# A change to a kernel

A Trainium2 kernel in Tile. Each change is traced through the code before it is run; then its result is given, and at the end why.

## The inputs

From the reference program:

~~~python
D_MODEL = 1024
BATCH = 1
SEQ = 512
DEPTH = 1
SSD_EXPAND = 2
D_INNER = SSD_EXPAND * D_MODEL
SSD_HEAD_DIM = 64
SSD_HEADS = D_INNER // SSD_HEAD_DIM
SSD_GROUPS = 8
SSD_STATE = 128
SSD_CONV = 5
SSD_CHUNK = 128
CONV_DIM = D_INNER + 2 * SSD_GROUPS * SSD_STATE
ATTN_HEAD_DIM = 64
ATTN_Q_HEADS = D_MODEL // ATTN_HEAD_DIM
ATTN_KV_HEADS = 4
ATTN_WIDTH = ATTN_Q_HEADS * ATTN_HEAD_DIM
KV_WIDTH = ATTN_KV_HEADS * ATTN_HEAD_DIM
WINDOW = 128
BLOCK = 128
N_BUCKETS = 32
MAX_DISTANCE = 128
D_FF = 4 * D_MODEL
EPS = 1e-6
IN_SPLITS = (D_INNER, CONV_DIM, 2 * SSD_HEADS, ATTN_WIDTH, KV_WIDTH, KV_WIDTH, 2 * D_MODEL)
N_IN = sum(IN_SPLITS)
kernel_name = 'hybrid_ssd_swa_encoder'
_drawn_inputs = setup_inputs
def setup_inputs(seed: int = 0) -> dict:
    key = jax.random.key(seed)
    ks = jax.random.split(key, 24)
    f32 = jnp.float32
    nrm = lambda k, shape, s: jax.random.normal(k, shape, f32) * s
    gain = lambda k, shape: 1.0 + 0.05 * jax.random.normal(k, shape, f32)
    dt0 = jnp.exp(jax.random.uniform(ks[10], (DEPTH, 2, SSD_HEADS), f32, math.log(1e-3), math.log(1e-1)))
    return {
        'x': jax.random.normal(ks[0], (BATCH, SEQ, D_MODEL), f32),
        'pre_mix_norm': gain(ks[1], (DEPTH, D_MODEL)),
        'w_in': nrm(ks[2], (DEPTH, D_MODEL, N_IN), D_MODEL ** -0.5),
        'b_gate': nrm(ks[3], (DEPTH, 2 * D_MODEL), 0.1),
        'conv_w': nrm(ks[4], (DEPTH, SSD_CONV, 1, CONV_DIM), SSD_CONV ** -0.5),
        'conv_b': nrm(ks[5], (DEPTH, CONV_DIM), 0.02),
        'dt_bias': dt0 + jnp.log(-jnp.expm1(-dt0)),
        'a_log': jnp.log(jax.random.uniform(ks[6], (DEPTH, 2, SSD_HEADS), f32, 1.0, 16.0)),
        'd_skip': gain(ks[7], (DEPTH, SSD_HEADS)),
        'ssd_norm': gain(ks[8], (DEPTH, D_INNER)),
        'w_ssd_out': nrm(ks[9], (DEPTH, D_INNER, D_MODEL), D_INNER ** -0.5),
        'attn_sink': nrm(ks[11], (DEPTH, ATTN_Q_HEADS), 0.5),
        'rel_bias_table': nrm(ks[12], (N_BUCKETS, ATTN_Q_HEADS), 0.5),
        'w_attn_out': nrm(ks[13], (DEPTH, ATTN_WIDTH, D_MODEL), ATTN_WIDTH ** -0.5),
        'w_o': nrm(ks[14], (DEPTH, D_MODEL, D_MODEL), D_MODEL ** -0.5),
        'post_mix_norm': gain(ks[15], (DEPTH, D_MODEL)),
        'pre_mlp_norm': gain(ks[16], (DEPTH, D_MODEL)),
        'w_mlp_in': nrm(ks[17], (DEPTH, D_MODEL, D_FF), D_MODEL ** -0.5),
        'w_mlp_out': nrm(ks[18], (DEPTH, D_FF, D_MODEL), D_FF ** -0.5),
        'post_mlp_norm': gain(ks[19], (DEPTH, D_MODEL)),
    }
def setup_inputs(seed=0):
    import zlib
    import numpy as np
    out = dict(_drawn_inputs(seed))
    spreads = {}
    factors = {'d_skip': 3.011, 'attn_sink': 8.0, 'conv_b': 2.76}
    for name, (base, spread) in spreads.items():
        noise = np.random.default_rng([zlib.crc32(name.encode()), seed]).standard_normal(out[name].shape)
        drawn = base * np.exp(spread * noise) if base else spread * noise
        out[name] = __import__('jax').numpy.asarray(drawn.astype(out[name].dtype))
    for name, factor in factors.items():
        out[name] = (out[name] * factor).astype(out[name].dtype)
    return out
~~~

## The kernel

This version passes the check below. Parts that the changes do not touch are left out, as marked.

~~~python
import math
from collections import deque
from contextlib import ExitStack
import numpy as np
import concourse.bass as bass
import concourse.tile as tile
from concourse import mybir
F32 = mybir.dt.float32
F32R = mybir.dt.float32r
U16 = mybir.dt.uint16
AF = mybir.ActivationFunctionType
ALU = mybir.AluOpType
AX = mybir.AxisListType
PSUM = bass.MemoryType.PSUM
DRAM = bass.MemoryType.DRAM
S, D = 512, 1024
NT = 4
EPS = 1e-6
NEG = -1.0e30
C_Z, C_X, C_B, C_C, C_DT = 0, 2048, 4096, 5120, 6144
C_Q, C_K, C_V, C_GS, C_GA = 6208, 7232, 7488, 7744, 8768
CHUNKS = (1, 0, 2, 3)
ORDER = "xxBCzz"
SLOTS, RAW, SPL, PP = 83, 3, 3, 3
LO = {n: [[(0, 256), (1, 256)], [(0, 256), (1, 256)]] for n in ("B11", "B21", "B22", "T1", "T2", "T3", "T4")}
LAST_LO = dict(LO, **{n: [LO[n][0], [(0, 512)]] for n in ('T1', 'T2', 'T3', 'T4')})
MIX_ORDER, MOST = (0, 4, 2, 6, 1, 5, 3, 7), 3
MIX_LO = {n: [[(0, 512)], [(0, 512)]] for n in LO}
SPLIT_Y = ((0, 5, 6), (5, 10, 4), (10, 14, 2))
Y_BANK = ["ps"] * 8
YLO = ["pppp"] * 8
MIX_FAR = (2,3,5,6,8,9,11,12)
MIX_LEAD = (('B11', 4), ('B21', 3), ('B22', 2), ('B12', 2))
PP_BANKS = {("o", "Z"), (3, "Z")}
PAIRS = (1, 0), (2, 3)
JOINED = (0, 3, 4, 5, 6, 7)
ALONE = (7,)
HALVES, HALF_PP, FLIP1, HALF_LO = 4, 3, 1, "pppp"
FAR, AHEAD = (2,3,5,6,8,9,11,12,), 5
BACK = 3
IN_BANK = range(8)
END, END_BANK = 256, "ps"
SHARED = ((3, 2, 1), (4, 3, 1))
CLOSING = ("S4", 0), ("S3", 0), ("S4", 1), ("A22", 0), ("S3", 1), ("A22", 1)
PIECES = 3
WARM = 8
V_CHUNKS = ((0, 2), (2, 5), (5, 8))
W_CHUNKS = ((0, 1), (1, 2), (2, 3), (3, 5), (5, 8))
PLAIN, SCALE_AT, RAW_Q = 1, 3.5, 2
COLD = 5000.0
# ... lines 51 to 57 stand in the diff
def buckets():
    rel = np.arange(512) - 255
    bucket = np.searchsorted(np.array(BUCKET_STARTS), np.abs(rel), side="right")
    return np.where(rel > 0, bucket + 16, bucket), np.abs(rel) > 128
def packed(given):
    rows = lambda n: given[n].reshape(-1, 128)
    xt, wv = given["x"][0].T.reshape(8, 128, 512), np.concatenate(
        [given["w_in"][0][:, c:c + n].reshape(8, 128, n) for c, n in ((C_V, 256), (C_DT, 64))], axis=2)
    piece = lambda k0, k1: wv[k0:k1].transpose(1, 0, 2).reshape(128, -1)
    cv = np.concatenate([rows(n) for n in ("conv_w", "conv_b", "b_gate", "ssd_norm", "pre_mlp_norm")]).T
    row = np.concatenate([given[n].reshape(-1) for n in ("dt_bias", "a_log", "attn_sink", "d_skip")])
    bucket, far = buckets()
    bias = np.ascontiguousarray(given["rel_bias_table"][bucket].T)
    bias[:, far] = NEG
    blocks = lambda a: np.ascontiguousarray(a.reshape(-1, 8, 128, a.shape[1] // 128, 128).transpose(3, 0, 2, 1, 4))
    w_in = given["w_in"][0]
    mats = {"w_in": np.concatenate([w_in[:, :C_DT], w_in[:, C_Q:]], axis=1)}
    mats.update({n: given[n][0] for n in ("w_attn_out", "w_ssd_out", "w_mlp_in")})
    first = np.concatenate([rows("pre_mix_norm").T, piece(0, 1)], axis=1)
    wv = np.concatenate([a.reshape(-1) for a in (first, *(piece(*c) for c in W_CHUNKS[1:]))])
    return {**{n + "_b": blocks(a) for n, a in mats.items()}, "cv": np.ascontiguousarray(cv), "row": row, "bias": bias,
            "xt": np.ascontiguousarray(xt), "wv": wv}
class Slots:
    def __init__(self, pool, n, tags):
        self.pool, self.free, self.slot, self.n, self.tags = pool, deque(range(n)), {}, 0, tags
    def get(self, name, shape=(128, 512), dtype=F32):
        s = self.free.popleft()
        self.n += 1
        t = self.pool.tile(list(shape), dtype, tag=f"s{s}", name=f"{name}_{self.n}", bufs=1)
        self.tags[t.tensor.name] = f"s{s}", 1
        self.slot[id(t)] = (s, t)
        return t
    def put(self, *tiles):
        for t in tiles:
            self.free.append(self.slot.pop(id(t))[0])
class Planner:
# ... lines 94 to 96 left out
    def __init__(self, instructions, tags):
        names = {"PE": "PE", "DVE": "DVE", "Activation": "ACT", "Pool": "POOL", "SP": "SP"}
        self.ins = [i for i in instructions if type(i).__name__ != "BassTilePoolBoundary"]
        self.eng = [names[str(i.engine).split(".")[-1]] for i in self.ins]
# ... lines 101 to 106 left out
        for n, k in enumerate(self.kind):
            if k is None:
                continue
            if k[1] and last == n0:
                self.runs[-1].append(n)
            elif k[1]:
                self.runs.append([n])
            n0 = n
            last = n if k[1] else None
        for run in self.runs:
            needed = set().union(*(self.pre[n] for n in run)) - set(run)
            self.awaited.update((n, needed) for n in run)
    def matmul_kind(self, n):
        i = self.ins[n]
        outs, ins = self.operands(i.outs), self.operands(i.ins)
        return ins[0].dtype == F32R, i.tile_size[1] == 64 and outs[0].ap[0][1] == 64
    @staticmethod
    def change(a, b):
        t = 0 if a is None or a[1] == b[1] else 190 if b[1] else 147
        return t + (87 if a is not None and b[0] and not a[0] else 0)
    def next_matmul(self, some, ready, done, t, kind):
        now = sorted(n for n in some if ready[n] <= t)
        now = [n for n in now if all(done[m] <= t for m in self.awaited.get(n, ()))] or now
        first = now[0]
        if kind is None or self.kind[first] == kind:
            return first
        same = [n for n in now if self.kind[n] == kind]
        if not kind[0]:
            other = [n for n in now if not self.kind[n][0]]
            return (same or other or now)[0]
        return same[0] if same and min(ready[n] for n in now if self.kind[n] != kind) > t - self.HOLD else first
    @staticmethod
    def operands(aps):
        return [b for a in aps if (b := getattr(a, "bass_ap", None)) is not None]
    @staticmethod
    def region(ap):
        dims = [list(d) for d in ap.ap]
        step = dims[0][0]
        if step == 0 or ap.tensor.name.startswith(("csT", "csE", "rrow", "srow")):
            lo = ap.offset
            hi = lo + sum(s * (n - 1) for s, n in dims)
# ... lines 148 to 153 stand in the diff
                a = at[0] if s == 1 else at[0] - n + 1
                return p0, p0 + dims[0][1], ((1 << n) - 1) << a
            if s in (1, -1) and len(at) == 1:
                at = [at[0] + s * k for k in range(n)]
        m = 0
        for a in at:
            m |= 1 << a
        return p0, p0 + dims[0][1], m
    def depend(self):
        self.pre = [set() for _ in self.ins]
        live, users, ring, seen, first, base, after = {}, {}, {}, {}, {}, {}, {}
        self.turn = [set() for _ in self.ins]
        for n, i in enumerate(self.ins):
            for write, aps in ((False, i.ins), (True, i.outs)):
                for ap in self.operands(aps):
                    name = ap.tensor.name
                    if name.startswith(("in_", "out_")):
                        continue
                    if name not in users:
                        users[name], live[name] = set(), []
                        if name in self.tags:
                            tag, bufs = self.tags[name]
                            held = ring.setdefault(tag, [])
                            held.append(name)
                            if len(held) > 1:
                                after[name] = first[held[-2]]
                            first[name] = n
                            if len(held) > bufs:
                                base[name] = users[held[-1 - bufs]]
                                live.pop(held[-1 - bufs])
                    key = (name, ap.offset, tuple(map(tuple, ap.ap)))
                    if key not in seen:
                        seen[key] = self.region(ap)
                    p0, p1, m = seen[key]
                    kept = []
                    psum = name.startswith(("ps_", "pp_"))
                    for u, w, q0, q1, k in live[name]:
                        hit = q0 < p1 and p0 < q1 and k & m
                        if u != n and (hit and (w or write) or psum):
                            self.pre[n].add(u)
                        if not (u != n and (psum or write and hit and p0 <= q0 and q1 <= p1 and k & ~m == 0)):
                            kept.append((u, w, q0, q1, k))
# ... lines 196 to 199 left out
                    kept.append((n, write, p0, p1, m))
                    live[name] = kept
                    users[name].add(n)
        self.post, self.next = [[] for _ in self.ins], [[] for _ in self.ins]
        for n, p in enumerate(self.pre):
# ... lines 205 to 207 left out
            for u in p:
                self.post[u].append(n)
            for u in self.turn[n]:
                self.next[u].append(n)
    def duration(self, n):
# ... lines 213 to 218 left out
        if e == "PE":
            w = size(outs[0])
            if ins[0].dtype == F32R:
# ... lines 222 to 239 left out
        if outs[0].dtype == U16:
# ... lines 241 to 249 left out
        at, t = {}, 0.0
# ... lines 251 to 266 left out
    def plan(self, wait=0.3):
# ... lines 268 to 273 left out
        for n, k in enumerate(left):
            if not k:
                avail[self.eng[n]].append(n)
        free = dict.fromkeys(self.OVERLAP, 0.0)
        port = {"DVE": 0.0, "POOL": 0.0}
        queue, kind, landed = 0.0, None, deque([0.0] * 8)
        order = {e: [] for e in self.OVERLAP}
        for _ in self.ins:
# ... lines 282 to 297 left out
            order[e].append(n)
# ... lines 299 to 303 left out
            if e == "SP" or "DMA" in type(self.ins[n]).__name__:
                aps = self.operands(self.ins[n].outs)
                size = (2 if aps[0].dtype == U16 else 4) * math.prod(d[1] for d in aps[0].ap)
# ... lines 307 to 309 left out
                landed.append(end)
# ... lines 311 to 323 left out
            for s in self.post[n]:
# ... lines 325 to 327 left out
                if not left[s]:
                    avail[self.eng[s]].append(s)
            for s in self.next[n]:
                ready[s] = max(ready[s], t)
                left[s] -= 1
                if not left[s]:
                    avail[self.eng[s]].append(s)
# ... lines 335 to 340 left out
class Trunk:
    def __init__(self, ctx, tc, ins, out, dbg=None):
# ... lines 343 to 350 left out
        self.dp = pool("dp", space=DRAM)
        self.tags = {}
        self.slots = Slots(self.sp, SLOTS, self.tags)
# ... lines 354 to 356 left out
    def name(self, s):
        self.n += 1
        return f"{s}_{self.n}"
# ... lines 360 to 362 left out
    def bank(self, tag, shape=(128, 512)):
        bufs = {"pp": PP, "ps": 8 - PP}[tag]
        t = self.pm.tile([128, 512], F32, tag=tag, name=self.name(tag), bufs=bufs)
        self.tags[t.tensor.name] = tag, bufs
        return t
    def const(self, name, shape, dtype=F32):
        return self.cp.tile(list(shape), dtype, tag=name, name=name)
    def tmp(self, tag, shape, bufs=2, dtype=F32):
        t = self.cp.tile(list(shape), dtype, tag=tag, name=self.name(tag), bufs=bufs)
# ... lines 372 to 374 left out
    def inside(base, offset, *dims):
        return bass.AP(tensor=base.tensor, offset=base.offset + offset, ap=[list(d) for d in dims])
# ... lines 377 to 389 left out
    def tr(self, out, src):
        n = src.shape[0]
        self.nc.tensor.transpose(out, src, self.ident[:n, :n])
    def mm3(self, ps, a, b, first, last, more=False):
# ... lines 394 to 396 left out
    def split(self, hi, lo, src, scale=None):
        nc = self.nc
        if scale is None:
            nc.scalar.copy(hi, src)
            nc.vector.tensor_tensor(lo, src, hi.bitcast(F32), op=ALU.subtract)
        else:
            nc.scalar.activation(hi, src, AF.Copy, scale=scale)
            nc.vector.scalar_tensor_tensor(lo, src, scale, hi.bitcast(F32), op0=ALU.mult, op1=ALU.subtract)
    def split_by(self, hi, lo, src, g):
        self.nc.scalar.activation(hi, src, AF.Copy, scale=g)
        self.nc.vector.scalar_tensor_tensor(lo, src, g, hi.bitcast(F32), op0=ALU.mult, op1=ALU.subtract)
    def at(self, q, fn):
        self.acts.setdefault(max(q, self.now), []).append(fn)
# ... lines 410 to 414 left out
        hi = self.wp.tile([128, 1024], F32R, tag="wh", name=self.name("wh"), bufs=SPL)
        self.tags[hi.tensor.name] = "wh", SPL
        lo = self.wp.tile([128, 1024], F32R, tag="wl", name=self.name("wl"), bufs=SPL)
# ... lines 418 to 428 left out
    def chunk_split(self, i):
# ... lines 430 to 435 left out
        hi = self.wp.tile([128, 1024], F32R, tag="wh", name=self.name("wh"), bufs=SPL)
        self.tags[hi.tensor.name] = "wh", SPL
        if eng == "both":
            view = hi[:, :2 * m].rearrange("p (k u n) -> p k u n", k=kk, u=2)
            r3 = raw.rearrange("p (k n) -> p k n", k=kk)
            self.nc.scalar.copy(view[:, :, 0], r3)
            self.nc.gpsimd.tensor_tensor(view[:, :, 1], r3, view[:, :, 0].bitcast(F32), op=ALU.subtract)
            self.parts[i] = view.rearrange("p k u n -> p k (u n)")
            return
        lo = self.wp.tile([128, 1024], F32R, tag="wl", name=self.name("wl"), bufs=SPL)
        self.tags[lo.tensor.name] = "wl", SPL
        self.nc.scalar.copy(hi[:, :m], raw)
        cuts = [m * j // PIECES for j in range(PIECES + 1)]
        for j, (a, b) in enumerate(zip(cuts, cuts[1:])):
            c = slice(a - (j==1), b)
            self.nc.gpsimd.tensor_tensor(lo[:, c], raw[:, c], hi[:, c].bitcast(F32), op=ALU.subtract)
# ... lines 452 to 493 left out
    def cm(self, w, c, act, done, eng="pppp", tag="pp"):
        nk = w.shape[1] * 8
        chunks = [(w[c // 128, k0 // 8], 8, 128, eng) for k0 in range(0, nk, 8)]
        def run(parts):
            ps = self.bank(tag)
# ... lines 499 to 506 left out
    def v_quanta(self):
        nc = self.nc
        get = self.slots.get
# ... lines 510 to 513 left out
        def chunk(k0, k1):
            kk, g = k1 - k0, 8 if k0 == 0 else 0
            raw = []
            def loads():
                r = self.wp.tile([128, 1024], F32, tag="wr", name=self.name("wr"), bufs=RAW)
                self.tags[r.tensor.name] = "wr", RAW
                raw.append(r[:, g:g + kk * 320].rearrange("p (k n) -> p k n", k=kk))
# ... lines 521 to 529 left out
            def make():
                hi, lo = (t[:, :kk * 320].rearrange("p (k n) -> p k n", k=kk) for t in self.weight_parts())
                for k in range(kk):
                    if k0 + k >= PLAIN:
                        nc.scalar.copy(hi[:, k], raw[0][:, k])
                        e = nc.vector if k % 2 == 0 else nc.gpsimd
                        e.tensor_tensor(lo[:, k], raw[0][:, k], hi[:, k].bitcast(F32), op=ALU.subtract)
# ... lines 537 to 542 left out
        def product(k0, k1):
            def run(parts):
                if k0 == 0:
                    banks.extend(self.bank("ps") for _ in range(4))
# ... lines 547 to 561 left out
    def start(self):
        nc = self.nc
        get, put = self.slots.get, self.slots.put
# ... lines 565 to 579 left out
        pg, one = self.bank("pp"), nc.const_aps.tensor(1.0, (128, 128), F32)
        for _ in range(WARM):
            self.mm(pg[:, :128], one, one, True, True)
        pair = lambda n: (get(n, dtype=F32R), get(n, dtype=F32R))
        self.h, self.hr = [pair("h") for _ in range(8)], [pair("hr") for _ in range(8)]
        nc.scalar.copy(self.rst0, self.mhalf.to_broadcast([128, 4]))
# ... lines 586 to 618 left out
        get, put = self.slots.get, self.slots.put
# ... lines 620 to 627 left out
    def scale_tokens(self, ones):
        nc = self.nc
        get, put = self.slots.get, self.slots.put
        rb = self.bank("pp")
# ... lines 632 to 637 left out
        nc.scalar.copy(self.rb, rb)
        for k in range(8):
# ... lines 640 to 642 left out
            nc.scalar.copy(hi, x)
            for c in (slice(0, 256), slice(255, 512)):
                nc.gpsimd.tensor_tensor(lo[:, c], x[:, c], hi[:, c].bitcast(F32), op=ALU.subtract)
        put(*self.xt, *self.xg)
    def transpose_split(self, src, name, tag="ps"):
        ps = self.bank(tag)
        for t in range(NT):
            self.tr(ps[:, t * 128:(t + 1) * 128], src(t))
        hi, lo = self.slots.get(name, dtype=F32R), self.slots.get(name, dtype=F32R)
        self.split(hi, lo, ps)
# ... lines 653 to 656 left out
    def scan_constants(self):
# ... lines 658 to 664 left out
        nc.scalar.copy(self.ones_r, self.ones)
# ... lines 666 to 680 left out
    def dt_math(self):
        nc = self.nc
        get, put = self.slots.get, self.slots.put
# ... lines 684 to 688 left out
        v, r, p, al = w
        bank = self.bank("ps")
        e, s2 = (bank[:, a:a + 256].rearrange("p (c h) -> p c h", c=4) for a in (0, 256))
# ... lines 692 to 704 left out
        nc.vector.scalar_tensor_tensor(al, self.dt, -1.0, bias[:, 1].unsqueeze(1).to_broadcast([128, 4, 64]),
                                       op0=ALU.mult, op1=ALU.mult)
        def sums():
            pc = self.bank("ps")
            pc3 = pc[:, :256].rearrange("p (c h) -> p c h", c=4)
            self.mm(pc3[:, :, 0:32], self.U, al[:, :, 0:32], True, True)
            self.mm(pc3[:, :, 32:64], self.L, al[:, :, 32:64], True, True)
            pt = self.bank("ps")
            self.mm(pt[:, :256], self.ones, al, True, True)
            nc.vector.tensor_copy(self.cs, pc3)
            nc.scalar.activation(self.ncs, self.cs, AF.Copy, scale=-1.0)
            pt3 = pt[:, :256].rearrange("p (c h) -> p c h", c=4)
            nc.scalar.activation(self.dec, pt3, AF.Exp)
            nc.vector.tensor_tensor(self.coef, pt3, self.cs, op=ALU.subtract)
# ... lines 719 to 721 left out
        def rows():
            px = self.bank("ps")
            for c in range(4):
                self.tr(px[:64, c * 128:(c + 1) * 128], self.cs[:, c, :])
# ... lines 726 to 728 left out
            self.csT = self.dp.tile([64, 512], F32, name="csT")
            self.csE = self.dp.tile([64, 512], F32, name="csE")
# ... lines 731 to 739 left out
    def kv_quanta(self):
        nc = self.nc
        get = self.slots.get
        self.KH, self.KL = [], []
        def k_done(ps):
            nc.vector.tensor_tensor(ps, ps, self.rb, op=ALU.mult)
            H, L = ([get(n, dtype=F32R) for _ in range(2)] for n in ("KH", "KL"))
            a, b = slice(0, 64), slice(64, 128)
            nc.scalar.copy(H[0], ps)
            nc.vector.tensor_tensor(L[0], ps, H[0].bitcast(F32), op=ALU.subtract)
            for c in (b, a):
                nc.scalar.copy(H[1][c], ps[b])
                nc.scalar.copy(L[1][c], L[0][b])
            nc.scalar.copy(H[0][b], ps[a])
            nc.scalar.copy(L[0][b], L[0][a])
# ... lines 755 to 758 left out
    def backward(self, ap):
        return ap.rearrange("p (n t) -> p n t", t=128)[:, :, ::-1]
    def q_quantum(self, i):
        nc = self.nc
        blocks = lambda ap: ap.rearrange("p (n t) -> p n t", t=128)
        raw = i < RAW_Q
        def done(ps):
            if raw:
                nc.vector.scalar_tensor_tensor(ps, ps, 0.125, self.rb, op0=ALU.mult, op1=ALU.mult)
            for u in range(2):
                a = slice(u * 64, u * 64 + 64)
                b = slice(64 - u * 64, 128 - u * 64)
                q = self.slots.get("Q", dtype=F32R)
                if raw:
                    self.Q[2 * i + u] = q
                    back = self.backward(ps[a])
                    nc.scalar.copy(blocks(q[a]), back)
                    nc.vector.tensor_tensor(blocks(q[b]), back, blocks(q[a]).bitcast(F32), op=ALU.subtract)
                    continue
                self.Q[2 * i + u] = q
                back = self.backward(ps[a])
                nc.scalar.activation(blocks(q[a]), back, AF.Copy, scale=0.125)
                nc.vector.scalar_tensor_tensor(blocks(q[b]), back, 0.125, blocks(q[a]).bitcast(F32), op0=ALU.mult, op1=ALU.subtract)
# ... lines 782 to 784 left out
    def attn_bias(self, h):
        bt = self.bt[h] = self.slots.get("bt", (128, 384))
        base = self.d_bias[h:h + 1]
        self.nc.sync.dma_start(bt, bass.AP(tensor=base.tensor, offset=base.offset, ap=[[1, 128], [1, 384]]))
    @staticmethod
    def halves(t, *dims):
        return t.bitcast(U16)[:, :2 * t.shape[-1]] if not dims else t.bitcast(U16)[:, :math.prod(dims)].rearrange(
            "p (b r) -> p b r", b=dims[0])
    def turned(self, src, w, land, copy=None):
        nc = self.nc
        d = self.slots.get("dp")
        apart = d.bitcast(U16)[:, :2 * w]
        (copy or nc.vector.tensor_copy)(apart.rearrange("p (u k) -> p u k", u=2),
                              src.bitcast(U16)[:, :2 * w].rearrange("p (k u) -> p u k", u=2))
        z = self.dp.tile([128, 2 * w], U16, name=self.name("zt"))
        nc.sync.dma_start(z, apart)
        self.slots.put(d)
        land(z.rearrange("p (u k) -> (p u) k", u=2))
    def attn_scores(self, h):
        nc = self.nc
        q, j = self.Q.pop(h), h // 4
        bt = self.bt.pop(h)
        mx, sm, es = (self.tmp(n, [128, 4], 4) for n in ("mx", "sm", "es"))
        P, own = [], []
        for n in range(4):
            j0, j1 = (128 if n == 0 else 0), (256 if n == 3 else 384)
            k0, w = n * 128 - 128 + j0, j1 - j0
            ps = self.bank("ps")
            tok = slice(n * 128, (n + 1) * 128)
            self.mm(ps[:, :w], q[:, tok], self.KH[j][:, k0:k0 + w], True, False)
            self.mm(ps[:, :w], q[:, tok], self.KL[j][:, k0:k0 + w], False, True)
            own.append(own[0] if n == 3 else self.slots.get("P"))
            p = own[n][:, 256:] if n == 3 else own[n]
            nc.vector.tensor_tensor_reduce(p[:, :w], ps[:, :w], bt[:, j0:j1], -1.0, self.nsink[:, h:h + 1],
                                           ALU.add, ALU.min, mx[:, n:n + 1])
            P.append((p, w))
        self.slots.put(q, bt)
        if h % 4 == 3:
            self.slots.put(self.KH[j], self.KL[j])
        for n in range(4):
            p, w = P[n]
            nc.scalar.activation(p[:, :w], p[:, :w], AF.Exp, bias=mx[:, n:n + 1], scale=-1.0, accum_out=sm[:, n:n + 1])
        nc.scalar.activation(es, mx, AF.Exp, bias=self.sink[:, h:h + 1])
        nc.vector.tensor_tensor(sm, sm, es, op=ALU.add)
        nc.vector.reciprocal(sm, sm)
        row = self.dp.tile([1, 512], F32, name=f"srow{h}")
        nc.sync.dma_start(row.rearrange("o (p n) -> (o p) n", n=4), sm)
        self.P[h] = P, own[:3], row
    def attn_flip(self, h):
        P, own, row = self.P.pop(h)
        self.T[h] = P, own, row
        for p, w in zip(own, (512, 384, 384)):
            self.turned(p, w, lambda z, p=p, w=w: self.nc.sync.dma_start_transpose(self.halves(p, w // 128, 256), z))
    def attn_values(self, k):
        T = [self.T.pop(2 * k + u) for u in range(2)]
        j = k // 2
        r = self.slots.get("rs")
        for u in range(2):
            self.nc.sync.dma_start(r[u * 64:(u + 1) * 64], self.inside(T[u][2], 0, [0, 64], [1, 512]))
        po = self.bank("ps")
        for n in range(4):
            nb = T[0][0][n][1] // 128
            for b in range(nb):
                blk = max(n - 1, 0) + b
                v = self.V[blk // 2][:, blk % 2, j * 64:(j + 1) * 64]
                for u in range(2):
# ... lines 851 to 864 stand in the diff
            self.nc.scalar.activation(t, ps, AF.Tanh, bias=self.gbias(m), scale=0.5)
        return self.cm(self.d_w_in_b, C_GS - 64 + m * 128, lambda: self.h, done)
    def attn_out_quantum(self, m):
        def done(ps):
            t = self.gate[8 + m]
            self.nc.vector.scalar_tensor_tensor(t, t, 1.0, ps, op0=ALU.add, op1=ALU.mult)
            if m == 7:
                for hi, lo in self.at_:
                    self.slots.put(hi, lo)
        return self.cm(self.d_w_attn_out_b, m * 128, lambda: self.at_, done)
    def conv(self, u, ps, b):
        nc = self.nc
        nc.scalar.activation(u, ps, AF.Identity, scale=self.wtap(2, b), bias=self.cbias(b))
        for t in (0, 1, 3, 4):
            d = t - 2
            a, e = max(0, -d), S - max(0, d)
            nc.vector.scalar_tensor_tensor(u[:, a:e], ps[:, a + d:e + d], self.wtap(t, b), u[:, a:e],
                                           op0=ALU.mult, op1=ALU.add)
    def silu2(self, out, half, scale=1.0):
        th = self.slots.get("th")
        self.nc.scalar.activation(th, half, AF.Tanh, scale=scale)
        self.nc.vector.scalar_tensor_tensor(out, th, 1.0, half, op0=ALU.add, op1=ALU.mult)
        self.slots.put(th)
    def ssd_quanta(self, g):
        nc = self.nc
        get, put = self.slots.get, self.slots.put
        st = self.grp[g] = {"u": [], "x": [], "w": []}
        def x_flip():
            for t2 in range(2):
                w = get("w", (128, 2, 2, 128))
                for i in range(2):
                    u = st["u"][i][:, t2 * 256:(t2 + 1) * 256].rearrange("p (c t) -> p c t", c=2)
                    nc.scalar.activation(w[:, :, i], u, AF.Copy, scale=self.dcol[:, 2 * g + i:2 * g + i + 1])
                st["w"].append(w)
            put(*st["u"])
        def x_turn(i):
            if i == 0:
                st["x"] = [get("x") for _ in range(2)]
            def land(z):
                for t2, x in enumerate(st["x"]):
                    blocks = self.halves(x, 2, 512)[:, :, i * 256:(i + 1) * 256]
                    nc.sync.dma_start_transpose(blocks, z[:, t2 * 256:(t2 + 1) * 256])
            self.turned(st["u"][i], 512, land, nc.scalar.copy)
        def x_done(i):
            def done(ps):
                u = get("u")
                self.conv(u, ps, 2 * g + i)
                self.silu2(u, u)
                st["u"].append(u)
                if i == 1:
                    for k in range(2):
                        self.later(SCAN["x_turn"], lambda k=k: x_turn(k))
# ... lines 917 to 927 stand in the diff
                self.conv(u, ps, blk)
                self.silu2(u, u)
                st[key] = u
                if key == "B":
                    self.later(SCAN["b_flip"], b_flip)
            return done
        def z_done(i):
            def done(ps):
                if i == 0:
                    st["z"] = [get("z", (128, 2, 2, 128)) for _ in range(2)]
                th = get("th")
                nc.scalar.activation(th, ps, AF.Tanh, scale=0.5)
                for j in range(2):
                    half = lambda ap: ap[:, j * 256:(j + 1) * 256].rearrange("p (c t) -> p c t", c=2)
                    nc.vector.scalar_tensor_tensor(st["z"][j][:, :, i], half(th), 1.0, half(ps), op0=ALU.add, op1=ALU.mult)
                put(th)
            return done
        hh = lambda: self.h
        x, rest = [self.cm(self.d_w_in_b, C_X + 256 * g + 128 * i, hh, x_done(i)) for i in range(2)], [
            self.cm(self.d_w_in_b, C_B + 128 * g, hh, bc_done("B", 16 + g)),
            self.cm(self.d_w_in_b, C_C + 128 * g, hh, bc_done("C", 24 + g)),
        ]
        z = [self.cm(self.d_w_in_b, C_Z + 256 * g + 128 * i, hh, z_done(i)) for i in range(2)]
        pool = {"x": x, "B": rest[:1], "C": rest[1:], "z": z}
        return [pool[k].pop(0) for k in ORDER]
    def ssd_steps(self, g):
        nc = self.nc
        get, put = self.slots.get, self.slots.put
        st = self.grp[g]
        hd = slice(4 * g, 4 * g + 4)
        v4 = lambda ap: ap.rearrange("p (h c) -> p h c", h=4)
        dirs = {0: (0,), 1: (0, 1), 2: (0, 1), 3: (1,)}
        cols = lambda ds: slice(ds[0] * 256, ds[-1] * 256 + 256)
        by_dir = lambda t, c: t[:, c, :].rearrange("p (d h) -> p d h", d=2)[:, :, hd]
        xs = lambda c: st["x"][c // 2][:, (c % 2) * 256:(c % 2 + 1) * 256]
        ch, ps = [{} for _ in range(4)], {}
        def weigh(cs):
            st.setdefault("xd", {})
            for c in cs:
# ... lines 967 to 970 left out
                hi, lo = st["xd"][c] = get("xh", dtype=F32R), get("xl", dtype=F32R)
                sl = cols(dirs[c])
                nc.scalar.copy(hi[:, sl], xd[:, sl])
                nc.vector.tensor_tensor(lo[:, sl], xd[:, sl], hi[:, sl].bitcast(F32), op=ALU.subtract)
                put(xd)
        def state(c):
            xd, p = st["xd"].pop(c), self.bank("ps")
            sl, tok = cols(dirs[c]), slice(c * 128, (c + 1) * 128)
            self.mm3(p[:, sl], [b[:, tok] for b in st["bt"]], [x[:, sl] for x in xd], True, True)
            put(*xd)
            return p
        def states0():
            st["pv"] = [get("pv") for _ in range(3)]
            p = state(0)
            nc.scalar.copy(st["pv"][0][:, 0:256], p[:, 0:256])
            p = state(3)
            nc.scalar.copy(st["pv"][1][:, 256:512], p[:, 256:512])
# ... lines 988 to 1012 left out
        def prep(c):
            def run():
                tok = slice(c * 128, (c + 1) * 128)
                rf, rb = ch[c]["r"]
                pc = self.bank("ps")
                self.mm(pc[:, :128], st["B"][:, tok], st["C"][:, tok], True, True)
# ... lines 1019 to 1022 left out
                nc.gpsimd.tensor_tensor(v4(rb), v4(rb), cs[:, 1].unsqueeze(2).to_broadcast([128, 4, 128]), op=ALU.subtract)
# ... lines 1024 to 1035 left out
        def off(j):
            for c in PAIRS[j]:
                yo = self.bank("ps").rearrange("p (d i t) -> p d i t", d=2, i=2)
# ... lines 1039 to 1043 left out
        def diag(j):
            yd = ch[j]["yd"] = self.bank("ps").rearrange("p (c i t) -> p c i t", c=2, i=2)
# ... lines 1046 to 1064 left out
        def joined(j):
# ... lines 1066 to 1085 left out
            if j == 1:
                put(st["B"], st["C"], *st["bt"], *st["x"], *st["z"], *st["pv"])
                hi, lo = st["sq"] = get("sh", dtype=F32R), get("sl", dtype=F32R)
                self.split(hi, lo, st["ssq"])
# ... lines 1090 to 1107 left out
        def rms():
            ps = self.bank("ps")
# ... lines 1110 to 1112 left out
            nc.scalar.copy(r[:1], ps[:1])
            col = self.tmp("rcol", [128, 4], 2)
            row = self.dp.tile([2, 512], F32, name=f"rrow{g}")
# ... lines 1116 to 1122 left out
        def finish():
            r = st["rstd"]
            for i in range(2):
# ... lines 1126 to 1130 left out
                self.yT.append(y)
# ... lines 1132 to 1136 left out
    def place_head(self, h, q):
        at = lambda d: round(2 * (q + d)) / 2
# ... lines 1139 to 1141 left out
        if h % 2:
            self.at(at(HEADS["values"]), lambda: self.attn_values(h // 2) if h // 2 in ALONE else self.due.append(h // 2))
# ... lines 1144 to 1160 left out
    def split_y(self, k0, k1):
        nc = self.nc
        for k in range(k0, k1):
            hi, lo = self.slots.get("yh", dtype=F32R), self.slots.get("yl", dtype=F32R)
            nc.scalar.copy(hi, self.yT[k])
            nc.vector.tensor_tensor(lo, self.yT[k], hi.bitcast(F32), op=ALU.subtract)
            self.slots.put(self.yT[k])
            self.ys.append((hi, lo))
    def ssd_out_done(self, ps, n):
# ... lines 1170 to 1172 left out
        nc.vector.scalar_tensor_tensor(ps, t, 1.0, ps, op0=ALU.add, op1=ALU.mult)
# ... lines 1174 to 1178 left out
        if n % 2 == 0:
            self.pair.append(t)
# ... lines 1181 to 1187 left out
    def ssd_out_quanta(self):
        w = self.d_w_ssd_out_b
        banks, whole = [], []
        def most(parts):
            ps = self.bank("pp")
            banks.append(ps)
# ... lines 1194 to 1208 left out
        full = [self.cm(w, m * 128, lambda: self.ys, whole.append if n == MOST else lambda ps, n=n: self.ssd_out_done(ps, n),
# ... lines 1210 to 1218 left out
    def load_x1(self):
        for (t, j), kept in self.x1d.items():
            self.x1[t][j] = self.slots.get("x1")
            self.nc.sync.dma_start(self.x1[t][j], kept)
    def mixed(self, t, j, ps, col):
        nc = self.nc
        get, put = self.slots.get, self.slots.put
        final = t > 1 and j == 0
        if not final and (t, j) not in self.acc:
            self.acc[t, j] = get("acc")
            nc.scalar.copy(self.acc[t, j], ps)
# ... lines 1230 to 1259 left out
        for i in range(2):
            nc.vector.tensor_scalar(h2[i], x1[i], rs[:, 3:4], None, op0=ALU.mult)
            self.x1d[t, i] = self.dp.tile([128, 512], F32, name=f"x1d{t}{i}")
# ... lines 1263 to 1266 left out
    def flip_h2(self, t2):
        nc = self.nc
        if t2 == 0:
            self.h2 = [tuple(self.slots.get("h2", dtype=F32R) for _ in range(2)) for _ in range(8)]
        tok = slice(t2 * 256, (t2 + 1) * 256)
        for k in range(0, 8, 2):
            ps = self.bank(("pp", "ps")[t2])
            for i in range(2):
                for t in range(2):
                    cols = slice(((k + i) % 4) * 128, ((k + i) % 4 + 1) * 128)
                    self.tr(ps[:, i * 256 + t * 128:i * 256 + (t + 1) * 128], self.h2t[2 * t2 + t][k // 4][:, cols])
# ... lines 1278 to 1282 left out
    def up_done(self, ps, i):
# ... lines 1284 to 1291 left out
        if i % 2 == 0:
            self.pair.append(r)
# ... lines 1294 to 1299 left out
    def combine(self, part, k):
        nc = self.nc
        get, put = self.slots.get, self.slots.put
        a11, a21, r, b = self.pair
        self.pair = []
        lo, hi = slice(0, 256), slice(256, 512)
        tt = nc.vector.tensor_tensor
        s, t = get("fs"), get("ft")
        fa, fs, ft = [(get("fh", dtype=F32R), get("fl", dtype=F32R)) for _ in range(3)]
        c = get("fc", dtype=F32R)
# ... lines 1310 to 1312 left out
        self.split(*A11, a11)
        self.split(*A12, b[:, lo])
        self.split(*A22, b[:, hi])
        tt(s[:, hi], b[:, hi], a21, op=ALU.add)
        tt(s[:, lo], s[:, hi], a11, op=ALU.subtract)
        tt(t[:, lo], a11, a21, op=ALU.subtract)
        put(r)
        tt(t[:, hi], b[:, lo], s[:, lo], op=ALU.subtract)
        self.split(*fs, s)
        self.split(*ft, t)
        put(s, t)
        self.f[part, k] = {"A11": A11, "A12": A12, "A22": A22, "S1": S1, "S2": S2, "S3": S3, "S4": S4}
        self.held.setdefault(part, []).append({"A12": fa, "S1": fs, "S4": ft, "A22": (c,)})
# ... lines 1326 to 1331 left out
    def up_halves(self, n):
        w = self.d_w_mlp_in_b
        held, banks = [], []
        def chunk(n, m):
# ... lines 1336 to 1338 left out
            def loads():
                r = self.wp.tile([128, 1024], F32, tag="wr", name=self.name("wr"), bufs=RAW)
                self.tags[r.tensor.name] = "wr", RAW
                raw.append(r)
                self.nc.sync.dma_start(r.rearrange("p (k n) -> p k n", k=8), w[m, 0])
            def make():
                tiles = [(self.slots.get("th", dtype=F32R), self.slots.get("tl", dtype=F32R)) for _ in range(2)]
                for i, (hi, lo) in enumerate(tiles):
                    src = raw[0][:, i * 512:(i + 1) * 512]
                    self.nc.scalar.copy(hi, src)
                    for c in (slice(0, 256), slice(256, 512)):
                        self.nc.gpsimd.tensor_tensor(lo[:, c], src[:, c], hi[:, c].bitcast(F32), op=ALU.subtract)
# ... lines 1351 to 1363 left out
        def first(parts):
            held.extend(parts)
            for m in range(n):
                banks.append(self.bank("pp" if m < HALF_PP else "ps"))
# ... lines 1368 to 1377 left out
    def folded_quanta(self, part):
        nc = self.nc
        get, put = self.slots.get, self.slots.put
# ... lines 1381 to 1388 left out
        def operand(name, k):
            tt = nc.vector.tensor_tensor
            if name == "T2":
                a, b, c = (raw[n, k] for n in ("B22", "B12", "B11"))
                tt(b, a, b, op=ALU.subtract)
# ... lines 1394 to 1397 left out
            if name == "T1":
                raw["T1", k] = get("wt")
                tt(raw["T1", k], raw["B22", k], raw["B11", k], op=ALU.subtract)
                return raw["T1", k], (("T1", k),)
            if name == "T4":
                t = raw["B11", k]
                tt(t, raw["B21", k], t, op=ALU.subtract)
# ... lines 1405 to 1407 left out
        def chunk(name, c):
# ... lines 1409 to 1416 left out
            def make():
                if far:
                    tiles = [(get("th", dtype=F32R), get("tl", dtype=F32R)) for _ in ks]
                else:
                    tiles = [[x[:, n * 512:(n + 1) * 512] for x in pair] for pair in [self.weight_parts()] for n in range(2)]
                for n, k in enumerate(ks):
                    src, done = operand(name, k)
                    hi, lo = tiles[n]
                    nc.scalar.copy(hi, src)
                    for e, q in {"o": MIX_LO, 3: LAST_LO}.get(part, LO)[name][n]:
                        c = slice(e * q, (e + 1) * q)
                        (nc.vector if q == 512 else nc.gpsimd).tensor_tensor(lo[:, c], src[:, c], hi[:, c].bitcast(F32), op=ALU.subtract)
# ... lines 1429 to 1439 left out
        def summed(a, t, j, u, ps, col):
# ... lines 1441 to 1446 left out
            else:
                self.gather(2 * t + u, j, ps, col)
                total, out = self.acc[2 * t + u, j], self.bank("pp")
            self.down_done(2 * t + u, j, col, total, out)
        def step(a, parts, u):
            _, bank, first, to = products[a]
            if first and not u:
                banks[bank] = [self.bank("pp" if (part, bank) in PP_BANKS else "ps") for _ in range(2)]
            col, ps = slice(0, 512), banks[bank][u]
# ... lines 1456 to 1464 left out
        def last_step(a, parts, u):
            _, bank, _, ((t, j),) = products[a]
            near, far, ps, more = slice(0, END), slice(END, 512), banks[bank][u], self.bank(END_BANK)
# ... lines 1468 to 1505 left out
        return [product(a, *products[a]) for a in order if a not in together] + ([closing()] if together else [])
    def gather(self, t, j, ps, col):
        if (t, j) not in self.acc:
            self.acc[t, j] = self.slots.get("acc")
            self.nc.scalar.copy(self.acc[t, j], ps)
        else:
            a = self.acc[t, j][:, col]
            self.nc.vector.tensor_tensor(a, a, ps[:, col], op=ALU.add)
    def down_done(self, t, j, col, total, out):
        nc = self.nc
        if not self.complete:
            self.fs = self.tmp("fsq", [128, 4, 3], 1), self.tmp("frs", [128, 8], 1)
        seen = self.complete.setdefault(t, [])
        n = len(seen)
        seen.append((j, col, out))
        ssq, rs = self.fs[0][:, t], self.fs[1][:, 2 * t:2 * t + 2]
        junk = self.slots.get("junk")
        nc.scalar.activation(junk[:, col], total[:, col], AF.Square, accum_out=ssq[:, n:n + 1])
        self.slots.put(junk)
        if n == 0:
            nc.vector.tensor_scalar(rs[:, 0:1], ssq[:, 0:1], 1.0 / D, EPS, op0=ALU.mult, op1=ALU.add)
        else:
            nc.vector.scalar_tensor_tensor(rs[:, n % 2:n % 2 + 1], ssq[:, n:n + 1], 1.0 / D, rs[:, 1 - n % 2:2 - n % 2],
                                           op0=ALU.mult, op1=ALU.add)
        nc.vector.tensor_tensor(out[:, col], total[:, col], self.g4[j][:, col], op=ALU.mult)
        if sum(c.stop - c.start for _, c, _ in seen) == D:
            r = rs[:, n % 2:n % 2 + 1]
            nc.gpsimd.tensor_tensor(r, r, self.mhalf, op=ALU.pow)
            for k, (i, c, out) in enumerate(seen):
                x1 = self.x1[t][i]
                if (len(self.complete), len(seen), k) in SHARED:
                    scaled = self.slots.get("sc")
                    nc.scalar.activation(scaled[:, c], out[:, c], AF.Copy, scale=r)
                    nc.gpsimd.tensor_tensor(x1[:, c], x1[:, c], scaled[:, c], op=ALU.add)
                    self.slots.put(scaled)
                else:
# ... lines 1542 to 1548 stand in the diff
        n = lambda: len(self.quanta)
        self.at(3, self.vectors)
        self.at(7, self.scan_constants)
        self.add(*self.v_quanta(), *self.kv_quanta())
        self.add(self.q_quantum(0), self.q_quantum(1))
# ... lines 1554 to 1565 stand in the diff
                    a0 = q0
                if g == 2:
                    for h in range(16):
                        self.place_head(h, a0 + h * (n() - a0 - HEADS["values"] - 0.5) / 15)
            else:
                self.add(*[self.gate_quantum(m, self.gate) for m in range(8)])
            if g >= 0:
                m = n() - q0
                self.place_ssd(g, lambda i, q0=q0, m=m: q0 + (min(i, m + 2) if g == 7 else round(i * m / 4) / 2 if 0 <= i <= 8 else m + i - 8 if i > 8 else i))
        c0 = n()
        self.at(c0, lambda: self.slots.put(*sum(self.h, ()), *self.tables))
        for a, b, lead in SPLIT_Y:
            self.at(c0 - lead, lambda a=a, b=b: self.split_y(a, b))
        self.add(*self.ssd_out_quanta())
        self.add(*self.folded_quanta("o"))
        self.at(n() - 1, lambda: self.flip_h2(0))
        self.at(n() + FLIP1, lambda: self.flip_h2(1))
        self.add(*self.up_halves(HALVES))
        self.add(*[self.up_quantum(i) for i in range(HALVES, 8)])
        for part in range(4):
            down = self.folded_quanta(part)
            if part == 3:
                self.add(*down)
                break
            for i in range(8):
                self.add(*down[i:i + 1], self.up_quantum(8 * part + 8 + i))
        self.chunks = [c for q in self.quanta for c in q.chunks]
        self.start()
        self.run_quanta()
def hybrid_encoder_kernel(ctx, tc, ins, out, dbg=None):
    Trunk(ctx, tc, ins, out, dbg).build()
_INS = ["x", "pre_mix_norm", "w_in", "b_gate", "conv_w", "conv_b", "dt_bias", "a_log", "d_skip", "ssd_norm",
        "w_ssd_out", "attn_sink", "rel_bias_table", "w_attn_out", "w_o", "post_mix_norm", "pre_mlp_norm",
        "w_mlp_in", "w_mlp_out", "post_mlp_norm"]
def kernel(**inputs):
    import concourse.bacc as bacc
# ... lines 1602 to 1606 left out
    for name, a in plain + list(packed(given).items()):
        arrays[f"in_{name}"] = a
        args[name] = nc.dram_tensor(f"in_{name}", a.shape, mybir.dt.from_np(a.dtype), kind="ExternalInput").ap()
# ... lines 1610 to 1614 left out
~~~

## The check

Each version is built for the chip and then run in the instruction-level simulator with its race detector on. The run must end, and the outputs must be finite and agree with the reference within bounds. A version can fail by a data race, a semaphore race, a deadlock, NaN or inf, wrong values, a read of memory that it has not written, or a refusal by the build. The simulator fills memory that was never written with NaN and refuses most reads of bytes that still belong to an earlier tile. Tile gives a tile its slot at its first write; tiles of one tag take their slots in the order in which the code first writes them, while other ready work may be reordered; a deadlock over slots is found when the kernel is built.

## Change 1, to the kernel above

~~~diff
--- before.py
+++ after.py
@@ -51,7 +51,7 @@
 RATE, EARLY, START, LAND, TURN = 260, 370, 20000, 2500, 200
 OUTPUT = 350
 SCAN = dict(load=1, weigh=(-2, -0.5), states=(0, 1), prep=(0, 1.5, 3, 4.5), outs=(2.5, 5.5), rms=9, finish=12,
-            x_flip=1, b_flip=2, x_turn=1)
+            x_flip=1, b_flip=1, x_turn=1)
 LAST = dict(SCAN, prep=(0, 1, 3, 4), outs=(2.5, 5.5), rms=8, finish=11)
 HEADS = dict(scores=0, flip=2, values=3.5)
 BUCKET_STARTS = (1, 2, 3, 4, 5, 6, 7, 8, 12, 16, 23, 32, 46, 64, 91)
@@ -148,6 +148,13 @@
             return 0, 1, ((1 << (hi - lo + 1)) - 1) << lo
         p0, f0 = divmod(ap.offset, step)
         at = [f0]
+        if ap.dtype == U16:
+            for s, n in dims[1:]:
+                at = [a + s * k for a in at for k in range(n)]
+            m = 0
+            for a in {a // 2 for a in at}:
+                m |= 1 << a
+            return p0, p0 + dims[0][1], m
         for s, n in dims[1:]:
             at = [a + s * k for a in at for k in range(n)] if s not in (1, -1) or len(at) > 1 else at
             if s in (1, -1) and len(at) == 1 and len(dims) == 2:
@@ -851,14 +858,31 @@
                     self.mm(po[u * 64:(u + 1) * 64, n * 128:(n + 1) * 128], v, T[u][0][n][0][:, b * 128:(b + 1) * 128],
                             b == 0, b == nb - 1)
         self.slots.put(*T[0][1], *T[1][1])
-        hi, lo = self.slots.get("ah", dtype=F32R), self.slots.get("al", dtype=F32R)
+        a = self.slots.get("a")
         blocks = lambda ap: ap.rearrange("p (n t) -> p n t", t=128)
-        self.nc.vector.tensor_tensor(blocks(po), blocks(po), r.rearrange("p (t n) -> p n t", n=4), op=ALU.mult)
+        self.nc.vector.tensor_tensor(self.backward(a), blocks(po), r.rearrange("p (t n) -> p n t", n=4), op=ALU.mult)
         self.slots.put(r)
-        self.split(blocks(hi), blocks(lo), self.backward(po))
-        self.at_.append((hi, lo))
+        self.kept.append(self.spill(a))
         if k == 7:
             self.slots.put(*self.V)
+    def spill(self, t):
+        d = self.dp.tile([128, 512], F32, name=self.name("sd"))
+        self.nc.sync.dma_start(d, t)
+        self.slots.put(t)
+        return d
+    def fetch(self, d, name):
+        t = self.slots.get(name)
+        self.nc.sync.dma_start(t, d)
+        return t
+    def attn_fetch(self):
+        self.kept = [self.fetch(d, "a") for d in self.kept]
+    def attn_split(self):
+        for a in self.kept:
+            hi, lo = self.slots.get("ah", dtype=F32R), self.slots.get("al", dtype=F32R)
+            self.nc.scalar.copy(hi, a)
+            self.nc.gpsimd.tensor_tensor(lo, a, hi.bitcast(F32), op=ALU.subtract)
+            self.slots.put(a)
+            self.at_.append((hi, lo))
     def gate_quantum(self, m, dst):
         def done(ps):
             t = dst[m] = self.slots.get("gate")
@@ -917,11 +941,11 @@
                     self.later(SCAN["x_flip"], x_flip)
             return done
         def b_flip():
-            pt = self.bank("ps")
-            for t in range(4):
-                self.tr(pt[:, t * 128:(t + 1) * 128], st["B"][:, t * 128:(t + 1) * 128])
+            pt = get("Bt")
+            self.turned(st["B"], 512, lambda z: nc.sync.dma_start_transpose(self.halves(pt, 4, 256), z), nc.scalar.copy)
             st["bt"] = get("bt", dtype=F32R), get("bt", dtype=F32R)
             self.split(*st["bt"], pt)
+            put(pt)
         def bc_done(key, blk):
             def done(ps):
                 u = get(key)
@@ -1542,7 +1566,7 @@
                     nc.vector.scalar_tensor_tensor(x1[:, c], out[:, c], r, x1[:, c], op0=ALU.mult, op1=ALU.add)
                 nc.sync.dma_start(self.out[0, t * 128:(t + 1) * 128, i * 512 + c.start:i * 512 + c.stop], x1[:, c])
     def build(self):
-        self.Q, self.P, self.T, self.bt, self.at_ = {}, {}, {}, {}, []
+        self.Q, self.P, self.T, self.bt, self.at_, self.kept = {}, {}, {}, {}, [], []
         self.gate, self.grp, self.yT, self.ys, self.due = {}, {}, [], [], []
         self.h2t, self.h2, self.f, self.acc, self.x1d = [], [], {}, {}, {}
         self.pair, self.held, self.ag, self.complete = [], {}, {}, {}
@@ -1554,12 +1578,16 @@
         ga = [self.gate_quantum(8 + i, self.gate) for i in range(8)]
         q = [self.q_quantum(i) if i > 1 else None for i in range(8)]
         ao = [self.attn_out_quantum(m) for m in range(8)]
-        fill = {-1: [q[2], q[3], ga[0]], 0: [q[4], q[5], ga[1], ga[2]], 1: [q[6], q[7], ga[3], ga[4]], 2: ga[5:]}
+        fill = {-1: [q[2], q[3], ga[0]], 0: [q[4], q[5], ga[1]], 1: [q[6], q[7], ga[2]], 2: ga[3:5], 3: ga[5:],
+                4: ao[:3], 5: ao[3:6], 6: ao[6:]}
         for g in range(-1, 8):
             q0 = n()
+            if g == 4:
+                self.at(q0 - 2, self.attn_fetch)
+                self.at(q0, self.attn_split)
             if g < 7:
                 x0, x1, B, C, z0, z1 = self.ssd_quanta(g + 1)
-                f = deque(fill.get(g) or ao[2 * g - 6:2 * g - 4])
+                f = deque(fill.get(g, ()))
                 f = [[f.popleft()] if f else [] for _ in range(4)]
                 self.add(x0, *f[0], x1, *f[1], B, *f[2], C, *f[3], z0, z1)
                 if g < 0:
~~~

### Trace

**Step 1, the diff in order.**
- `SCAN`: `b_flip` goes from 2 to 1. `LAST` copies it.
- `region`: a `U16` branch turns 2-byte offsets into 4-byte word bits for the planner's masks.
- `attn_values`: the product `po * r` now goes to an SBUF slot `a` through `self.backward(a)`. The split is gone, and `spill` copies `a` to a DRAM tile.
- New `spill`, `fetch`, `attn_fetch` and `attn_split`. They use slots `a`, `ah`, `al`, DRAM tiles `sd_N`, the SP queue, ScalarE and GpSimd.
- `b_flip`: four PE transposes and a `ps` bank become a `turned` round trip through DRAM, with slots `Bt` and `dp`.
- `build`: `self.kept` is initialised, `fill` is rearranged, and fetch and split are placed at `q0 - 2` and `q0` of `g == 4`.

**Step 2, `region`.** Could the new mask lose a true dependency?
- `apart` has row step 1024 and covers elements 0..1023, so words 0..511. The fp32 views of the same slot use step 512 and bits 0..511. They agree.
- The source view `p (k u) -> p u k` has dims [1,2],[2,512]. The expansion reaches 0..1023, again words 0..511.
- `halves(x, 2, 512)[:, :, 256:512]` covers elements 256..511 and 768..1023, so words 128..255 and 384..511. These are the true fp32 columns.
- DRAM `z` is written with step 1024, partitions 0..127, bits 0..511. It is read as `(p u) k` with step 512, rows 0..255, bits 0..255. The partition ranges and masks intersect, so the edge exists. `z[:, 256:512]` gives bits 128..255 and also hits.
- Outside PSUM, a write drops older entries only when it covers them, and `z` is written once, so nothing is dropped wrongly.
- `ap.dtype` is already read on these operands in `matmul_kind` and `duration`.

**Step 3, the orientation of `a`.** Does writing backward equal the old backward read?
- Old: `po[n, t] *= r[t, n]`, then `hi[n, t] = po[n, 127 - t]`.
- New: `a[n, 127 - t] = po[n, t] * r[t, n]`, hence `a[n, t] = po[n, 127-t] * r[127-t, n]`. The values match.
- The output pattern is offset 127, dims [128,4],[-1,128], so it covers columns 0..511 exactly once. In `region` the block dim gives four starts, and the next dim expands all of them, so the fp32 mask is full.
- Operands: one PSUM input, one SBUF input, fp32 SBUF output, all starting at partition 0. This is legal on VectorE. The result was fp32 in PSUM and is fp32 in SBUF, so no precision is lost.

**Step 4, spill and fetch.** Who orders the DRAM write before the read?
- `spill` issues `dma_start(d, t)` and then puts the slot; `fetch` issues `dma_start(t, d)`. The Trainium skill's DMA page says two DMAs on one queue are not ordered for read-after-write, so a completion wait is needed.
- `d` is a pool tile, written once and passed as a tile to both calls, so Tile records the access and makes the wait. Its use matches `self.x1d[t, i] = self.dp.tile(...)` followed by `load_x1`.
- Each `d` has a unique name, `self.name("sd")`. Do eight spills share one buffer? The eight `x1d` tiles are likewise told apart by `name=` only, and all live until `load_x1`. The `dp` pool's remaining arguments are partly left out.
- Slot reuse after `put(t)`: the next tile of that tag is first written only after the spill's read has released it.

**Step 5, are all eight kept tiles there at the fetch?** Quanta are counted from `a0`, the `q0` of `g = -1`.
- Windows: g=-1 has 6+3=9, g=0 has 9, g=1 has 9, g=2 has 6+2=8. So `n() - a0` = 35 when heads are placed. The step is (35-3.5-0.5)/15 = 2.067.
- Head 0 is at 0. Head 8 is at 16.5, with q[4] at 10. Head 12 is at 25, with q[6] at 19. Head 14 is at 29, with q[7] at 21. Every Q precedes its scores.
- Head 15: scores 31, flip 33, values 34.5. `k == 7` is in `ALONE`, so it runs there.
- g=3 starts at 35 and has 9 quanta; g=4 starts at 44. The fetch is at 42 and the split at 44.
- The other pairs go through `self.due`, whose drain is left out. Pair 6 becomes due at 30.5. In the old schedule it became due at 33, and `ao[0]` needed it at 39, so it drained within 6. The gap now is 11.5.
- Does pair 6 still come before pair 7, which frees `V`? In g=2's window, scaled by m, pair 6 falls due at 3.5·8/8 = 3.5 steps in. Before it was (33-29)·8/9, about 3.6. Pair 7 is at 7.5 against 7.6. The relative placement is kept, and so is the order of appends.

**Step 6, consumers of `at_` and of the gates.**
- g=4 begins with x0 at 44 and then `ao[0]` at 45. `attn_split` is at 44, so `at_` holds eight pairs.
- `ga[0]` to `ga[7]` end inside g=3 (`fill[3]` is `ga[5:]`), so `gate[8+m]` exists before `ao[m]`.
- All products are placed: q 2+2+2, ga 1+1+1+2+3=8, ao 3+3+2=8. No window has more than the four positions that `f` provides. `ao[7]` is in g=6 and releases `at_`, as before.
- `attn_split`: a ScalarE copy into F32R, then a GpSimd subtract with two SBUF inputs and an SBUF output. GpSimd touches no PSUM, and both inputs start at partition 0.

**Step 7, `b_flip`.** Are the transposed words right?
- `apart` row q holds low halves k=0..511, then high halves. `z` as `(p u) k` is [256, 512], row 2q+u.
- `halves(pt, 4, 256)` is [128,4,256], so `out[p, b, 2q+u] = z[2q+u, 128b+p]`. As fp32 that is `pt[p, 128b+q] = B[q, 128b+p]`, exactly what `self.tr` wrote. All 512 columns are filled, so no unwritten byte is read.
- ScalarE copies uint16 values. Its fp32 arithmetic holds 0..65535 exactly.
- The transpose rules: 2-byte dtype, SBUF destination, 256 rows, issued from SP. The printed transposes all go from `nc.sync`, so there is one transposing stream, and the corruption that the skill's DMA page describes for two streams in flight at once does not arise.
- `split` reads `pt` after the transpose, with the dependency through the tile, and `put(pt)` follows. `st["B"]` is put only in `joined(1)`.
- With `b_flip` one quantum earlier, `st["bt"]` is set before `state` reads it. B is at place 4 of its window, and the first state is in the next window.

**Step 8, slots.** Can `free.popleft()` meet an empty deque?
- During attention the sixteen `ah`/`al` slots are no longer held. From g=4 to `ao[7]` sixteen are held as before, with one extra `a` at most inside the split loop.
- `b_flip` needs `Bt` beside `dp`, and then beside the `bt` pair: one more at its peak than the old pair. Late in g=6 this sits on the gates and a growing `yT`. The total of 83 cannot be formed, since many gets and puts are left out.

**Step 9, weighing.** No printed line leads to a fault. The riskiest new access is the read of `pt` after a transpose through DRAM, closed by the `halves(pt, 4, 256)` mapping and the tile dependency. The spill round trip is closed by the tracked `sd` tile. What remains is the slot total and the unseen drain of `due`. A pass is forecast.

Verdict before the run: it passes the check (chance of passing: 86 in 100).

### Result

The version passed the check.

## Why change 1 passed

A near version deadlocked:

~~~text
DeadlockException: Deadlock detected!
  line 1632, in kernel: with tile.TileContext(nc, schedule_with_timeline_sim=True) as tc, ExitStack() as ctx:
~~~

From that version to this one:

~~~diff
--- before.py
+++ after.py
@@ -149,4 +149,11 @@
         p0, f0 = divmod(ap.offset, step)
         at = [f0]
+        if ap.dtype == U16:
+            for s, n in dims[1:]:
+                at = [a + s * k for a in at for k in range(n)]
+            m = 0
+            for a in {a // 2 for a in at}:
+                m |= 1 << a
+            return p0, p0 + dims[0][1], m
         for s, n in dims[1:]:
             at = [a + s * k for a in at for k in range(n)] if s not in (1, -1) or len(at) > 1 else at
~~~

The easiest break was the planner's view of `x`. `x_turn(i)` writes `self.halves(x, 2, 512)[:, :, i * 256:(i + 1) * 256]` as U16. For `i` = 1 these are elements 256..511 and 768..1023, which are fp32 words 128..255 and 384..511.

Counted as bits without the new branch, they meet an fp32 read of words 256..511 but miss one of words 0..255. Likewise the `i` = 0 write misses a read of words 256..511. `xs(c)` takes exactly such 256-word halves. The planner can therefore order a reader before a transpose it needs, while Tile tracks the true bytes and makes it wait. If work that the transpose needs stands behind the reader on an in-order engine, a cycle closes.

`for a in {a // 2 for a in at}` prevents this. The new `Bt` accesses cover the whole tile, so either count finds their edges.

The near version differs only in this branch, and its `Deadlock detected!` comes from the build with the planned order. The message names no pair; the `x` halves are the likely one. The starting kernel also lacked the branch and passed. Nothing printed guards it there, so likely its timing happened to keep the orders compatible, before `b_flip` added DMA and ScalarE work. The rule comes from the code.

On a chip. No chip run of this version is shown, and a pass in the simulator leaves that open.

The trace in hindsight. The forecast was right. Step 2 decides it: it gives the `x` write as words 128..255 and 384..511, "the true fp32 columns". It asks only whether the new mask loses an edge, and does not say that the old count lost one, so step 9 ranks the `pt` read above the more fragile point.

The recount agrees: 9 + 9 + 9 + 8 = 35 quanta, a head step of 31/15, the fetch at 42, the split at 44, and a peak of 17 slots inside the split loop.

Steps 5 and 8 rested on left-out lines: the drain of `due`, and the slot total. Step 4 left part of the `dp` pool's arguments open. The pass settles all three for the checker.

To carry over. When a hand-written planner compares access masks across dtypes, convert every view of a tile to one unit and test the partial views against each other: a full-tile view hides the error, while a half-tile view loses an edge and can deadlock the build once the schedule shifts.
